# A change to a kernel

A Trainium2 kernel in raw Bass. Each change is traced through the code before it is run; then its result is given, and at the end why.

## The inputs

From the reference program:

~~~python
D_MODEL = 1024
BATCH = 1
SEQ = 512
DEPTH = 2
CHUNK = 64
ROPE_THETA = 10000.0
EPS = 1e-6
NEG = -1e30
N_BRANCH = 3
A_HEADS = 8
A_KV_HEADS = 2
A_HEAD_DIM = 64
A_WINDOW = 128
A_WIN_CHUNKS = A_WINDOW // CHUNK
A_WIDTH = A_HEADS * A_HEAD_DIM
A_KV_WIDTH = A_KV_HEADS * A_HEAD_DIM
B_HEADS = 4
B_KEY_DIM = 64
B_VAL_DIM = 128
B_GATE_RANK = 16
B_GATE_TAU = 16.0
B_KW = B_HEADS * B_KEY_DIM
B_WIDTH = B_HEADS * B_VAL_DIM
C_HEADS = 8
C_Q_RANK = 256
C_KV_RANK = 128
C_NOPE = 64
C_ROPE = 32
C_V = 64
C_WIDTH = C_HEADS * C_V
Q_BLOCK = 128
IN_SIZES = (
    A_WIDTH, A_KV_WIDTH, A_KV_WIDTH, A_WIDTH,
    B_KW, B_KW, B_WIDTH, B_GATE_RANK, B_WIDTH,
    C_Q_RANK, C_KV_RANK, C_ROPE, C_WIDTH,
    N_BRANCH * D_MODEL,
)
IN_WIDTH = sum(IN_SIZES)
kernel_name = "hybrid_swa_gla_mla_gated_merge"
_drawn_inputs = setup_inputs
def setup_inputs(seed: int = 0) -> dict:
    key = jax.random.key(seed)
    ks = jax.random.split(key, 18)
    f32 = jnp.float32
    def nrm(k, shape, scale):
        return jax.random.normal(k, shape, f32) * scale
    return {
        "x": nrm(ks[0], (BATCH, SEQ, D_MODEL), 1.0),
        "norm_g": 1.0 + nrm(ks[1], (DEPTH, D_MODEL), 0.02),
        "w_in": nrm(ks[2], (DEPTH, D_MODEL, IN_WIDTH), D_MODEL ** -0.5),
        "a_sinks": nrm(ks[3], (DEPTH, A_HEADS), 0.5),
        "w_oa": nrm(ks[4], (DEPTH, A_WIDTH, D_MODEL), A_WIDTH ** -0.5),
        "w_alpha": nrm(ks[5], (DEPTH, B_GATE_RANK, B_KW), B_GATE_RANK ** -0.5),
        "b_alpha": nrm(ks[6], (DEPTH, B_KW), 0.1),
        "b_head_g": 1.0 + nrm(ks[7], (DEPTH, B_VAL_DIM), 0.02),
        "w_ob": nrm(ks[8], (DEPTH, B_WIDTH, D_MODEL), B_WIDTH ** -0.5),
        "cq_g": 1.0 + nrm(ks[9], (DEPTH, C_Q_RANK), 0.02),
        "w_uq": nrm(ks[10], (DEPTH, C_Q_RANK, C_HEADS * (C_NOPE + C_ROPE)), C_Q_RANK ** -0.5),
        "ckv_g": 1.0 + nrm(ks[11], (DEPTH, C_KV_RANK), 0.02),
        "w_ukv": nrm(ks[12], (DEPTH, C_KV_RANK, C_HEADS * (C_NOPE + C_V)), C_KV_RANK ** -0.5),
        "w_oc": nrm(ks[13], (DEPTH, C_WIDTH, D_MODEL), C_WIDTH ** -0.5),
        "w_out": nrm(ks[14], (DEPTH, D_MODEL, D_MODEL), D_MODEL ** -0.5),
        "final_g": 1.0 + nrm(ks[15], (D_MODEL,), 0.02),
    }
def setup_inputs(seed=0):
    import zlib
    import numpy as np
    out = dict(_drawn_inputs(seed))
    spreads = {}
    factors = {'norm_g': 2.807,
     'a_sinks': 64.0,
     'b_alpha': 2.679,
     'b_head_g': 6.168,
     'cq_g': 8.0,
     'ckv_g': 8.0,
     'final_g': 8.214}
    for name, (base, spread) in spreads.items():
        noise = np.random.default_rng([zlib.crc32(name.encode()), seed]).standard_normal(out[name].shape)
        drawn = base * np.exp(spread * noise) if base else spread * noise
        out[name] = __import__('jax').numpy.asarray(drawn.astype(out[name].dtype))
    for name, factor in factors.items():
        out[name] = (out[name] * factor).astype(out[name].dtype)
    return out
~~~

## The kernel

This version passes the check below. Parts that the changes do not touch are left out, as marked.

~~~python
from contextlib import ExitStack
import numpy as np
import concourse.bass as bass
from concourse import mybir
F32 = mybir.dt.float32
F32R = mybir.dt.float32r
ALU = mybir.AluOpType
ACT = mybir.ActivationFunctionType
AX_X = mybir.AxisListType.X
DEPTH, D, S, CHUNK, P = 2, 1024, 512, 64, 128
EPS, NEG = 1e-6, -1e30
KT = D // P
TT = S // P
NC = S // CHUNK
A_HEADS, A_KV, A_DH = 8, 2, 64
GROUP = A_HEADS // A_KV
B_HEADS, B_DK, B_DV, B_RANK, B_TAU = 4, 64, 128, 16, 16.0
C_HEADS, C_QR, C_KVR, C_NOPE, C_ROPE, C_V = 8, 256, 128, 64, 32, 64
C_DH = C_NOPE + C_ROPE
A_SCALE, C_SCALE = A_DH ** -0.5, C_DH ** -0.5
BR = 512 // P
PX, PY = 0, 1
PQA = 2
PN1 = 6
PQB = 10
PCQ, PCKV = 12, 14
PN2 = 15
PG = [19, 35, 54]
PM = [23, 39, 58]
PO = [31, 50, 66]
PUKV, PUQ = 47, 48
PW = 70
PIECES = 78
RAW, HL = 3, 3
LATE = 2
WARM = 17
def outputs_of(p):
    if PN1 <= p < PN1 + 4 or PN2 <= p < PN2 + 4:
        return 0
    if any(o <= p < o + 4 for o in PO):
        return 2
    return {PUKV: 8, PUQ: 3, PUQ + 1: 3}.get(p, 1)
def first_output(p):
    return sum(outputs_of(q) for q in range(p))
def signals_before(p):
    return sum(max(outputs_of(q), 1) for q in range(p))
def gate_index(p):
    for b in range(3):
        if PG[b] <= p < PG[b] + 4:
            return b, p - PG[b]
        if PM[b] <= p < PM[b] + 8:
            return b, 4 + p - PM[b]
    return None
def make_schedule():
    todo = [("split_x", 0)]
    def piece(*ps):
        for p in ps:
            for q in range(4):
                todo.append(("quarter", 4 * p + q))
    def half(p, n):
        todo.extend(("quarter", 4 * p + 2 * n + q) for q in range(2))
    def step(*names):
        for name, i in names:
            todo.append((name, i))
# ... lines 65 to 119 left out
    step(("tanh", 11))
    def quarters(n):
        for _ in range(min(n, len(fill))):
            q = fill.pop(0)
            todo.append(("quarter", q))
            g = gate_index(q // 4)
            if q % 4 == 3 and g is not None:
                b, j = g
                todo.append(("tanh", 12 * b + j))
                if 1 <= j <= BR:
                    todo.append(("silu", BR * b + j - 1))
    fill = [4 * p + q for p in [*range(PO[0], PO[0] + 4), *range(PG[1], PG[1] + 12)] for q in range(4)]
    na = TT * A_KV
    quarters(28)
    for s in range(na + 3):
        y, last = divmod(s - 3, A_KV)
        if s >= 3:
            todo.append(("value_a", s - 3))
        if 2 <= s < na + 2:
            todo.append(("turn", s - 2))
        if s < na:
            todo.append(("score_a", s))
        quarters(1)
        if y >= 1 and last == 0:
            todo.append(("y_lo", y - 1))
        quarters(1)
        if y >= 0 and last:
            todo.append(("y_hi", y))
        quarters(1)
        if s < na:
            todo.append(("divide_a", s))
    quarters(len(fill))
    todo.append(("y_lo", TT - 1))
    piece(PUKV, PUQ, PUQ + 1, *range(PO[1], PO[1] + 4))
    fill = [4 * p + q for p in range(PG[2], PG[2] + 12) for q in range(4)]
    nc_ = TT * C_HEADS
    quarters(10)
    for i in range(nc_ + 3):
        if 2 <= i < nc_ + 2:
            todo.append(("turn", na + i - 2))
        if i < nc_:
            todo.append(("score_c", i))
        if i >= 3:
            todo.append(("value_c", i - 3))
        if i not in (12, 14):
            quarters(1)
        y, h = divmod(i - 3 + 1, C_HEADS)
        if y >= 1 and 1 <= h < 4:
            todo.append((("turn_y", "y_hi", "y_lo")[h - 1], TT + y - 1))
    quarters(1)
    todo.append(("turn_y", 2 * TT - 1))
    quarters(1)
    todo.append(("y_hi", 2 * TT - 1))
    quarters(len(fill))
    todo.append(("y_lo", 2 * TT - 1))
    piece(*range(PO[2], PO[2] + 4), *range(PW, PW + KT))
    return todo
SCHEDULE = make_schedule()
AUX = [s for s in SCHEDULE if s[0] in ("rms", "rstd_nat", "gla_gate", "gla_decay", "gla_end", "latent",
                                       "gla_norm", "turn_y")]
G_X, G_BH, G_CQ, G_CKV, SINKS = 0, 8, 9, 11, 12
PARAMS = 20
ONES, IDENT, LATER, MEMBER = 0, 128, 256, 384
CONSTS = 386
class Signal:
    def __init__(self, ctx, nc, name, per_layer, before=0):
        self.sem = ctx.enter_context(nc.semaphore(name))
        self.per_layer, self.before = per_layer, before
    def at(self, layer, n):
        assert n > 0 or self.before > 0, "a wait on a register's value needs it above zero"
        return layer * self.per_layer + (self.before + max(n, 1 - self.before))
def build_hybrid_trunk(nc, x_t, pieces, params, alpha, tables, consts, final_g, out_t, k_rope_dram, q_rope_dram):
    with ExitStack() as ctx:
        def sb(name, shape, dt=F32):
            return ctx.enter_context(nc.sbuf_tensor(name, shape, dt))
        def sig(name, per_layer, before=0):
            return Signal(ctx, nc, name, per_layer, before)
        xt = sb("xt", [P, KT, S])
        act_hi = sb("act_hi", [P, KT, S], F32R)
        act_lo = sb("act_lo", [P, KT, S], F32R)
# ... lines 200 to 215 left out
        con = sb("con", [P, CONSTS])
        par_all = sb("par_all", [P, DEPTH, PARAMS])
        par = sb("par", [P, PARAMS])
        alpha_all = sb("alpha_all", [P, DEPTH, B_HEADS * B_DK])
        w_alpha = sb("w_alpha", [P, B_HEADS * B_DK])
        fin_g = sb("fin_g", [P, KT])
# ... lines 222 to 230 left out
        recip = sb("recip", [P, A_HEADS])
        ones, ident = con[:, ONES:ONES + P], con[:, IDENT:IDENT + P]
        later, member = con[:, LATER:LATER + P], con[:, MEMBER:MEMBER + 2]
        prob, prob_t = [work[:, i, :] for i in range(3)], [work[:, 3 + i, :] for i in range(2)]
# ... lines 235 to 243 left out
        v_c = bank_a[:, 4096:6144].rearrange("p (t n) -> p t n", t=TT)
        sq = [merged[:, 0, :], merged[:, 1, :]]
        sq_sum, ln_ms, ab1, second = merged[:, 2, :], merged[:, 3, :], merged[:, 4, :], merged[:, 5, :]
        lat_rstd = merged[:, 6, :]
        state = merged[:, 0:4, :].rearrange("p a (c j v) -> p (a c) j v", c=2, j=2)
# ... lines 249 to 255 left out
        ring = [ctx.enter_context(nc.psum_tensor(f"ring{i}", [P, S], F32)) for i in range(3)]
        nat = [ctx.enter_context(nc.psum_tensor(f"nat{i}", [P, S], F32)) for i in range(4)]
        aux = ctx.enter_context(nc.psum_tensor("aux", [P, S], F32))
# ... lines 259 to 261 left out
        par_loaded, setup_loaded = sig("par_loaded", 0), sig("setup_loaded", 0)
        x_loaded = [sig(f"x_loaded{i}", 0) for i in range(KT // 2)]
        eps_set = sig("eps_set", 0)
        hi_split, lo_split = sig("hi_split", PIECES), sig("lo_split", PIECES)
# ... lines 266 to 268 left out
        x_hi, x_lo = sig("x_hi", KT), sig("x_lo", KT)
        x_sq, x_acc = sig("x_sq", KT, KT - LATE), sig("x_acc", KT, KT - LATE)
        warm_set = sig("warm_set", 0)
        act_used = sig("act_used", 3, 3)
        aux_ready, aux_free = sig("aux_ready", len(AUX)), sig("aux_free", len(AUX), 1)
        n_norms = 3 + B_HEADS
        log_set, rough_set, newton = sig("log_set", n_norms), sig("rough_set", n_norms), sig("newton", 2 * n_norms)
# ... lines 276 to 281 left out
        gla_soft = sig("gla_soft", 6)
        nat_free = sig("nat_free", 8)
        v_cleared, v_shifted = sig("v_cleared", 1), sig("v_shifted", 32)
        lat_sq, lat_acc, lat_rs = sig("lat_sq", 3), sig("lat_acc", 1), sig("lat_rs", 2)
        lat_norm, lat_hi_set, lat_lo_set = sig("lat_norm", 3), sig("lat_hi_set", 3), sig("lat_lo_set", 3)
        state_in, state_set = sig("state_in", 4), sig("state_set", 2 * NC)
        read_done, read_sq, read_rs = sig("read_done", B_HEADS), sig("read_sq", B_HEADS), sig("read_rs", B_HEADS)
        read_norm = sig("read_norm", B_HEADS)
        y_pre_set, y_hi_set, y_lo_set = sig("y_pre_set", B_HEADS), sig("y_hi_set", 12), sig("y_lo_set", 12)
        gate_tanh, silu_set = sig("gate_tanh", 36), sig("silu_set", 12)
        n_steps = TT * A_KV + TT * C_HEADS
        scores_done = sig("scores_done", n_steps)
        masked = sig("masked", A_KV + TT * C_HEADS)
        top_set = sig("top_set", 2 * TT * A_KV + TT * C_HEADS)
        neg_top_set, exp_done = sig("neg_top_set", n_steps), sig("exp_done", n_steps)
        turn_done, turn_out, value_done = (sig("turn_done", n_steps), sig("turn_out", n_steps),
                                           sig("value_done", n_steps))
        denom_set, divided = sig("denom_set", 2 * TT * A_KV + TT), sig("divided", TT * A_KV)
        o_read = sig("o_read", 2 * TT, 1)
        sink_neg = sig("sink_neg", 1)
        merged_set = sig("merged_set", 2 * KT)
        merge_hi, merge_lo = sig("merge_hi", KT), sig("merge_lo", KT)
        gained, scaled_dve, scaled_pool = sig("gained", 0), sig("scaled_dve", 0), sig("scaled_pool", 0)
        out_sent = [sig("out_sent_sp", 0), sig("out_sent_act", 0)]
        DVE_TILES = 6
        def attention_of(step):
            if step < TT * A_KV:
                return "a", step // A_KV, step % A_KV, step // A_KV
            c = step - TT * A_KV
            return "c", c // C_HEADS, c % C_HEADS, TT + c // C_HEADS
        LN_EXP = "natural_log_exp_and_others"
        SETUP = 16 * 4
        block = ctx.enter_context(nc.Block())
        @block.sync
        def _(sp):
            for i in range(RAW):
                if i == 1:
                    sp.wait_ge(x_loaded[0].sem, 16)
                sp.dma_start(raw[:, i, :], pieces[i]).then_inc(raw_loaded[i].sem, 16)
                if i == 1:
                    sp.dma_start(rope[:, :, :], tables).then_inc(setup_loaded.sem, 16)
            with sp.Fori(1, DEPTH * PIECES // RAW) as group:
                for i in range(RAW):
                    sp.wait_ge(lo_split.sem, group * RAW + (i - RAW + 1))
                    sp.dma_start(raw[:, i, :], pieces[group * RAW + i]).then_inc(raw_loaded[i].sem, 16)
            for j in range(DVE_TILES):
                sp.wait_ge(scaled_dve.sem, j + 1)
                sp.dma_start(out_t[:, j, :], gates[:, j, :]).then_inc(out_sent[0].sem, 16)
            sp.wait_ge(out_sent[0].sem, 16 * DVE_TILES)
            sp.wait_ge(out_sent[1].sem, 16 * (KT - DVE_TILES))
        @block.gpsimd
        def _(pool):
            with pool.Fori(0, DEPTH * PIECES // RAW) as group:
                for i in range(RAW):
                    pool.wait_ge(hi_split.sem, group * RAW + (i + 1))
                    nc.gpsimd.tensor_tensor(w_lo[:, i, :], raw[:, i, :], w_hi[:, i, :].bitcast(F32),
                                            ALU.subtract).then_inc(lo_split.sem, 1)
            pool.wait_ge(rstd_set.sem, rstd_set.at(DEPTH, 1))
            for j in range(DVE_TILES, KT):
                pool.wait_ge(gained.sem, j + 1)
                nc.gpsimd.tensor_tensor(gates[:, j, :], gates[:, j, :], rstd[:, :], ALU.mult).then_inc(scaled_pool.sem, 1)
        @block.tensor
        def _(pe):
            def project(layer, quarter):
# ... lines 346 to 361 left out
                else:
                    jobs = [(0, k, k) for k in range(KT)]
                lo, hi = len(jobs) * part // 4, len(jobs) * (part + 1) // 4
                for n in range(lo, hi):
                    o, k, kw = jobs[n]
                    if natural:
# ... lines 368 to 376 left out
                        ops = [(act_hi[:, k, o * P:(o + 1) * P], whi[:, wv]),
                               (act_lo[:, k, o * P:(o + 1) * P], whi[:, wv]),
                               (act_hi[:, k, o * P:(o + 1) * P], wlo[:, wv])]
                        done = n == len(jobs) - 1
                    else:
                        r = first_output(p) + o
# ... lines 383 to 418 left out
            def aux_bank(layer, u):
                pe.wait_ge(aux_free.sem, aux_free.at(layer, u))
# ... lines 421 to 425 left out
            with pe.Fori(0, DEPTH) as layer:
                u = 0
                for name, i in SCHEDULE:
# ... lines 429 to 431 left out
                    if (name, i) == ("rms", 0):
                        aux_bank(layer, u)
                        pe.wait_ge(setup_loaded.sem, SETUP)
                        pe.wait_ge(x_acc.sem, x_acc.at(layer, LATE))
                        mm = pe.matmul(aux[:, :], ones, sq_sum, start=True, stop=True)
                    elif name == "rstd_nat":
# ... lines 438 to 459 left out
                    elif name == "latent":
# ... lines 461 to 463 left out
                        else:
                            pe.wait_ge(lat_sq.sem, lat_sq.at(layer, 3))
                        mm = pe.matmul(aux[:, :], ones, sq_sum if i == 0 else sq[0], start=True, stop=True)
                    elif name == "gla_state":
                        ready, n = (nat_free, 8) if i < 2 else (state_set, 4 * (i - 1))
# ... lines 469 to 473 left out
                        for c in range(2):
                            rows = slice(CHUNK * c, CHUNK * (c + 1))
                            bank = nat[2 * (i % 2) + c]
                            for h in range(B_HEADS):
                                half = slice(64 * (h % 2), 64 * (h % 2) + 64)
                                col = (h // 2) * P
                                mm = pe.matmul(bank[half, col:col + P], k_dec[rows, i, h * B_DK:(h + 1) * B_DK],
                                               v_b[rows, i, h * B_DV:(h + 1) * B_DV], start=True, stop=True)
                        mm.then_inc(state_in.sem, 1)
                    elif name == "gla_read":
# ... lines 484 to 486 left out
                        for c in range(NC):
                            cs = slice(CHUNK * c, CHUNK * (c + 1))
                            mm = pe.matmul(nat[i][:, cs], state[half, c, i // 2, :], q_b[half, i // 2, cs],
                                           start=True, stop=True)
                        mm.then_inc(read_done.sem, 1)
                    elif name == "gla_norm":
                        aux_bank(layer, u)
                        pe.wait_ge(read_sq.sem, read_sq.at(layer, i + 1))
                        mm = pe.matmul(aux[:, :], ones, o_sq[i % 2], start=True, stop=True)
                    elif name == "score_a":
                        qt, g = divmod(i, A_KV)
# ... lines 498 to 503 left out
                        for hh in range(GROUP):
                            h = g * GROUP + hh
                            for c in range(2):
                                q0 = qt * P + c * CHUNK
                                k0, skip = (q0 - CHUNK, 0) if q0 else (0, CHUNK)
                                mm = pe.matmul(bank[c * 64:c * 64 + 64, hh * P + skip:(hh + 1) * P],
                                               q_a[:, h, q0:q0 + CHUNK],
                                               k_a[:, g, k0:q0 + CHUNK], start=True, stop=True)
                        mm.then_inc(scores_done.sem, 1)
                    elif name == "score_c":
# ... lines 514 to 520 left out
                        mm = pe.matmul(nat[i % 2][:, 0:n], q_c[0:C_DH, h, qt * P:(qt + 1) * P],
                                       k_c[0:C_DH, h, 0:n], start=True, stop=True)
                        mm.then_inc(scores_done.sem, 1)
                    elif name == "turn":
# ... lines 525 to 534 left out
                    elif name in ("value_a", "value_c"):
# ... lines 536 to 539 left out
                        if h == 0 and q_all > 0:
                            pe.wait_ge(o_read.sem, o_read.at(layer, q_all))
                        pe.wait_ge(turn_out.sem, turn_out.at(layer, step + 1))
                        pt = prob_t[step % 2]
                        if kind == "a":
                            for c in range(2):
                                for r in range(2):
                                    mm = pe.matmul(o_t[r * 64:r * 64 + 64, 2 * h:2 * h + 2, c * 64:c * 64 + 64],
                                                   (v_as, v_a)[c][:, qt, h * A_DH:(h + 1) * A_DH],
                                                   pt[:, :].rearrange("p (a r c n) -> p r c a n", a=2, r=2, c=2)[:, r, c],
                                                   start=True, stop=True)
                        else:
                            for b in range(qt + 1):
                                mm = pe.matmul(o_bank[:, h * C_V:(h + 1) * C_V], pt[:, b * P:(b + 1) * P],
                                               v_c[:, b, h * C_V:(h + 1) * C_V], start=b == 0, stop=b == qt)
                        mm.then_inc(value_done.sem, 1)
                    elif name == "turn_y":
                        aux_bank(layer, u)
                        pe.wait_ge(o_read.sem, o_read.at(layer, i + 1))
                        for f in range(BR):
                            mm = pe.transpose(aux[:, f * P:(f + 1) * P], y_nat[:, f * P:(f + 1) * P], ident)
                    if (name, i) in AUX:
                        mm.then_inc(aux_ready.sem, 1)
                        u += 1
            pe.wait_ge(x_acc.sem, x_acc.at(DEPTH, LATE))
            pe.wait_ge(aux_free.sem, aux_free.at(DEPTH, 0))
            pe.matmul(aux[:, :], ones, sq_sum, start=True, stop=True).then_inc(aux_ready.sem, 1)
        @block.scalar
        def _(act):
            def split_hi(layer, p):
                i = p % RAW
                act.wait_ge(raw_loaded[i].sem, raw_loaded[i].at(layer, 16 * (p // RAW + 1)))
                act.wait_ge(proj_done.sem, proj_done.at(layer, signals_before(p - HL + 1) if p >= HL else p - HL + 1))
                nc.scalar.activation(w_hi[:, p % HL, :], raw[:, i, :], ACT.Copy).then_inc(hi_split.sem, 1)
            def rms_of(layer, u, place, dst, n, tmp):
                act.wait_ge(aux_ready.sem, aux_ready.at(layer, u + 1))
                nc.scalar.activation(tmp, aux[:, :], ACT.Ln, scale=1.0 / n, bias=eps[:, 0:1]).then_inc(log_set.sem, 1)
                act.wait_ge(log_set.sem, log_set.at(layer, place + 1))
                nc.scalar.activation(dst, tmp, ACT.Exp, scale=-0.5).then_inc(rough_set.sem, 1)
            def square(layer, n, buffer_used=True):
                if buffer_used:
                    act.wait_ge(x_acc.sem, x_acc.at(layer, n - 2))
                nc.scalar.activation(sq[n % 2], xt[:, (n - 1 - LATE) % KT, :], ACT.Square).then_inc(x_sq.sem, 1)
            act.dma_start(par_all[:, :, :], params).then_inc(par_loaded.sem, 16)
            for j in range(KT // 2):
                act.dma_start(xt[:, 2 * j:2 * j + 2, :], x_t[:, 2 * j:2 * j + 2, :]).then_inc(x_loaded[j].sem, 16)
            act.dma_start(con[:, :], consts).then_inc(setup_loaded.sem, 16)
            act.dma_start(alpha_all[96:96 + B_RANK + 1, :, :], alpha).then_inc(setup_loaded.sem, 16)
            act.dma_start(fin_g[:, :], final_g).then_inc(setup_loaded.sem, 16)
            act.wait_ge(par_loaded.sem, 16)
            for n in range(LATE + 1, KT + 1):
                act.wait_ge(x_loaded[(n - 1 - LATE) // 2].sem, 16)
                square(-1, n, buffer_used=n > LATE + 2)
            with act.Fori(0, DEPTH) as layer:
                u = 0
                for name, i in SCHEDULE:
                    if name == "split_x":
                        nc.scalar.activation(par[:, :], par_all[:, bass.ds(layer, 1), :].rearrange("p a n -> p (a n)"),
                                             ACT.Copy).then_inc(par_set.sem, 1)
                        split_hi(layer, 0)
                        act.wait_ge(par_set.sem, par_set.at(layer, 1))
                        for j in range(KT):
                            act.wait_ge(x_loaded[j // 2].sem, 16)
                            act.wait_ge(proj_free.sem, proj_free.at(layer, j + 1 - KT))
                            if j < 6:
                                act.wait_ge(act_used.sem, act_used.at(layer, j // 2 - 2))
                            elif j == 6:
                                act.wait_ge(proj_done.sem, proj_done.at(layer, 0))
                            nc.scalar.activation(act_hi[:, j, :], xt[:, j, :], ACT.Copy,
                                                 scale=par[:, G_X + j:G_X + j + 1]).then_inc(x_hi.sem, 1)
                            if j == 2:
                                split_hi(layer, 1)
                        for n in range(1, LATE + 1):
                            square(layer, n)
                        split_hi(layer, 2)
# ... lines 615 to 618 left out
                    elif name == "quarter" and i % 4 == 3:
# ... lines 620 to 622 left out
                        if p in (PCQ, PCQ + 1, PCKV):
# ... lines 624 to 627 left out
                            elif n == 0:
                                act.wait_ge(x_acc.sem, x_acc.at(layer, LATE))
                            nc.scalar.activation(sq[n % 2], latent[:, n, :], ACT.Square).then_inc(lat_sq.sem, 1)
                        if p >= PO[2] and p < PO[2] + 4:
                            for o in range(2):
                                j = 2 * (p - PO[2]) + o
                                act.wait_ge(merged_set.sem, merged_set.at(layer, KT + j + 1))
                                nc.scalar.activation(act_hi[:, j, :], merged[:, j, :], ACT.Copy,
                                                     scale=0.5).then_inc(merge_hi.sem, 1)
                        if PW < p <= PW + KT - LATE:
                            act.wait_ge(proj_free.sem, proj_free.at(layer, first_output(p)))
                            square(layer, LATE + p - PW)
                        if p == PUKV:
                            act.wait_ge(k_rope_saved.sem, k_rope_saved.at(layer, 32))
# ... lines 642 to 672 left out
                    elif name == "gla_gate":
                        act.wait_ge(aux_ready.sem, aux_ready.at(layer, u + 1))
                        tile = soft[:, 2 * i:2 * i + 2, :].rearrange("p t n -> p (t n)")
                        nc.scalar.activation(tile, aux[:, :], ACT.Abs).then_inc(gla_soft.sem, 1)
                        act.wait_ge(gla_soft.sem, gla_soft.at(layer, 3 * i + 1))
                        nc.scalar.activation(tile, tile, ACT.Exp, scale=-1.0).then_inc(gla_soft.sem, 1)
                        act.wait_ge(gla_soft.sem, gla_soft.at(layer, 3 * i + 2))
                        nc.scalar.activation(tile, tile, ACT.Ln, bias=1.0).then_inc(gla_soft.sem, 1)
                    elif name == "gla_decay":
                        act.wait_ge(aux_ready.sem, aux_ready.at(layer, u + 1))
                        nc.scalar.activation(dec[:, 2 * i:2 * i + 2, :].rearrange("p t n -> p (t n)"), aux[:, :],
                                             ACT.Exp).then_inc(aux_free.sem, 1)
                    elif name == "gla_end":
                        act.wait_ge(aux_ready.sem, aux_ready.at(layer, u + 1))
                        nc.scalar.activation(decay[:, :], aux[:, 0:2 * NC], ACT.Exp).then_inc(aux_free.sem, 1)
                    elif name == "latent":
                        if i == 1:
# ... lines 690 to 751 left out
            for j in range(KT):
                act.wait_ge(proj_free.sem, proj_free.at(DEPTH, j + 1 - KT))
                if j >= KT - LATE:
                    square(DEPTH, j - (KT - LATE) + 1)
                nc.scalar.activation(gates[:, j, :], xt[:, j, :], ACT.Copy,
                                     scale=fin_g[:, j:j + 1]).then_inc(gained.sem, 1)
            rms_of(DEPTH, 0, 0, rstd[:, :], D, ln_ms)
            for j in range(DVE_TILES, KT):
                act.wait_ge(scaled_pool.sem, j - DVE_TILES + 1)
                act.dma_start(out_t[:, j, :], gates[:, j, :]).then_inc(out_sent[1].sem, 16)
        @block.vector
        def _(dve):
            def add_square(layer, n):
                dve.wait_ge(x_sq.sem, x_sq.at(layer, n))
                if n == LATE + 1:
                    nc.vector.tensor_copy(sq_sum, sq[n % 2]).then_inc(x_acc.sem, 1)
                else:
                    dve.wait_ge(x_acc.sem, x_acc.at(layer, n - 1))
                    nc.vector.tensor_tensor(sq_sum, sq_sum, sq[n % 2], ALU.add).then_inc(x_acc.sem, 1)
            def refine(layer, u, place, y, n):
                dve.wait_ge(rough_set.sem, rough_set.at(layer, place + 1))
                nc.vector.tensor_tensor(y_nat[:, :], y, y, ALU.mult).then_inc(newton.sem, 1)
                dve.wait_ge(newton.sem, newton.at(layer, 2 * place + 1))
                nc.vector.scalar_tensor_tensor(y_nat[:, :], aux[:, :], n * EPS, y_nat[:, :], ALU.add,
                                               ALU.mult).then_inc(aux_free.sem, 1)
                dve.wait_ge(aux_free.sem, aux_free.at(layer, u + 1))
                nc.vector.tensor_scalar(y_nat[:, :], y_nat[:, :], -0.5 / n, 1.5, ALU.mult,
                                        ALU.add).then_inc(newton.sem, 1)
                dve.wait_ge(newton.sem, newton.at(layer, 2 * place + 2))
                return nc.vector.tensor_tensor(y, y_nat[:, :], y, ALU.mult)
            def rotary_products(layer, before, first, second_half, cos, sin, rows, last_reader=None):
                if before:
                    dve.wait_ge(rope_out.sem, rope_out.at(layer, before))
                ops = [(0, first, cos), (1, second_half, sin), (2, second_half, cos), (3, first, sin)]
                for n, (slot, half, table) in enumerate(ops):
                    last = nc.vector.tensor_tensor(work[rows, slot, :], half, table, ALU.mult)
                    last.then_inc(rope_prod.sem, 1)
            def evacuated(layer, p, n=1):
                dve.wait_ge(proj_done.sem, proj_done.at(layer, signals_before(p) + n))
            def gate_branch(layer, i, bank):
                dve.wait_ge(silu_set.sem, silu_set.at(layer, BR * (2 + i // TT)))
                if i > 0:
                    dve.wait_ge(y_lo_set.sem, y_lo_set.at(layer, BR + i))
                ts = slice((i % TT) * P, (i % TT + 1) * P)
                return nc.vector.tensor_tensor(y_pre[:, :].rearrange("p (f n) -> p f n", f=BR),
                                               bank[:, :].rearrange("p (f n) -> p f n", f=BR),
                                               gates[:, 0:BR, ts], ALU.mult)
            nc.vector.memset(o_rstd, 0.0).then_inc(warm_set.sem, 1)
            nc.vector.memset(eps[:, :], EPS).then_inc(eps_set.sem, 1)
            for free in (proj_free, aux_free, o_read):
                dve.sem_inc(free.sem, free.before)
            for n in range(LATE + 1, KT + 1):
                add_square(-1, n)
            with dve.Fori(0, DEPTH) as layer:
                u = 0
                for name, i in SCHEDULE:
                    if name == "split_x":
                        for j in range(KT):
                            dve.wait_ge(x_hi.sem, x_hi.at(layer, j + 1))
                            nc.vector.scalar_tensor_tensor(act_lo[:, j, :], xt[:, j, :], par[:, G_X + j:G_X + j + 1],
                                                           act_hi[:, j, :].bitcast(F32), ALU.mult,
                                                           ALU.subtract).then_inc(x_lo.sem, 1)
                        for n in range(1, LATE + 1):
                            add_square(layer, n)
                        nc.vector.tensor_scalar(neg_sink[:, :], par[:, SINKS:SINKS + A_HEADS], -1.0, None,
                                                ALU.mult).then_inc(sink_neg.sem, 1)
                        nc.vector.memset(ab1[96:128, :], 1.0).then_inc(ones_row.sem, 1)
                        nc.vector.memset(v_as[0:64, 0, :], 0.0).then_inc(v_cleared.sem, 1)
                    elif name == "rms":
                        refine(layer, u, 0, rstd[:, :], D).then_inc(rstd_set.sem, 1)
                        dve.wait_ge(rstd_set.sem, rstd_set.at(layer, 1))
                        dve.wait_ge(setup_loaded.sem, SETUP)
                        nc.vector.tensor_tensor(cos_r, rope[:, 0, :], rstd[:, :], ALU.mult).then_inc(rope_scaled.sem, 1)
                        nc.vector.tensor_tensor(sin_r, rope[:, 1, :], rstd[:, :], ALU.mult).then_inc(rope_scaled.sem, 1)
                    elif name == "rope_k":
                        dve.wait_ge(rope_scaled.sem, rope_scaled.at(layer, 2))
                        evacuated(layer, PY)
# ... lines 829 to 850 left out
                    elif name == "rstd_nat":
                        dve.wait_ge(aux_ready.sem, aux_ready.at(layer, u + 1))
                        nc.vector.tensor_copy(rstd_nat[:, :], aux[:, :].rearrange("p (t n) -> p t n", t=TT)[:, :, 0]
                                              ).then_inc(aux_free.sem, 1)
                    elif name == "gla_gate":
                        dve.wait_ge(gla_soft.sem, gla_soft.at(layer, 3 * i + 3))
                        nc.vector.scalar_tensor_tensor(
                            log_a[:, 2 * i:2 * i + 2, :].rearrange("p t n -> p (t n)"), aux[:, :], 0.0,
                            soft[:, 2 * i:2 * i + 2, :].rearrange("p t n -> p (t n)"), ALU.min,
                            ALU.subtract).then_inc(aux_free.sem, 1)
# ... lines 861 to 906 left out
                    elif name in ("score_a", "score_c"):
# ... lines 908 to 912 left out
                        if kind == "a":
# ... lines 914 to 917 left out
                            nc.vector.tensor_reduce(top[:, par2, :], sc, AX_X, ALU.max,
                                                    negate=True).then_inc(top_set.sem, 1)
                            dve.wait_ge(top_set.sem, top_set.at(layer, 2 * step + 1))
                            heads = slice(h * GROUP, (h + 1) * GROUP)
# ... lines 922 to 927 left out
                        else:
# ... lines 929 to 931 left out
                            nc.vector.tensor_reduce(top[:, par2, 0:1], bank[:, 0:n], AX_X, ALU.max,
                                                    negate=True).then_inc(top_set.sem, 1)
                            dve.wait_ge(top_set.sem, top_set.at(layer, 2 * TT * A_KV + i + 1))
                            nc.vector.tensor_scalar(neg_top[:, par2, 0:1], top[:, par2, 0:1], C_SCALE, None,
                                                    ALU.mult).then_inc(neg_top_set.sem, 1)
                    elif name == "turn_y":
                        dve.wait_ge(aux_ready.sem, aux_ready.at(layer, u + 1))
                        gate_branch(layer, i, aux).then_inc(aux_free.sem, 1)
                    elif name == "divide_a":
                        dve.wait_ge(exp_done.sem, exp_done.at(layer, i + 1))
# ... lines 942 to 957 left out
                    elif name in ("value_a", "value_c"):
# ... lines 959 to 963 left out
                        elif kind == "c" and h == C_HEADS - 1:
# ... lines 965 to 967 left out
                            if qt > 0:
                                v = AUX.index(("turn_y", q_all - 1))
                                dve.wait_ge(aux_ready.sem, aux_ready.at(layer, v + 1))
                            nc.vector.tensor_tensor(y_nat[:, :].rearrange("p (h n) -> p h n", h=C_HEADS),
                                                    o_bank[:, :].rearrange("p (h n) -> p h n", h=C_HEADS),
                                                    recip[:, :].unsqueeze(2).broadcast_to([P, C_HEADS, C_V]),
                                                    ALU.mult).then_inc(o_read.sem, 1)
                    elif name == "quarter" and i % 4 == 3:
# ... lines 976 to 1021 left out
                        elif PCQ <= p <= PCKV:
# ... lines 1023 to 1025 left out
                            if p == PCQ + 1:
                                dve.wait_ge(lat_sq.sem, lat_sq.at(layer, 2))
                                nc.vector.tensor_tensor(sq_sum, sq[0], sq[1], ALU.add).then_inc(lat_acc.sem, 1)
                        elif p in range(PO[0], PO[0] + 4) or p in range(PO[1], PO[1] + 4) or p in range(PO[2], PO[2] + 4):
                            b = [o <= p < o + 4 for o in PO].index(True)
                            for o in range(2):
                                j = 2 * (p - PO[b]) + o
                                evacuated(layer, p, o + 1)
                                z = ring[(first_output(p) + o) % 3][:, :]
                                dve.wait_ge(gate_tanh.sem, gate_tanh.at(layer, 12 * b + 4 + j + 1))
                                tile = gates[:, 4 + j, :]
                                nc.vector.scalar_tensor_tensor(merged[:, j, :] if b == 0 else tile, tile, 1.0, z,
                                                               ALU.add, ALU.mult).then_inc(proj_free.sem, 1)
                                dve.wait_ge(proj_free.sem, proj_free.at(layer, first_output(p) + o + 1))
                                if b > 0:
                                    nc.vector.tensor_tensor(merged[:, j, :], merged[:, j, :], tile,
                                                            ALU.add).then_inc(merged_set.sem, 1)
                            if b == 2:
# ... lines 1044 to 1066 left out
                                cos, sin = rope[:, 2, :], rope[:, 3, :]
                                nc.vector.tensor_tensor(work[:, 0, :], ra, cos, ALU.mult).then_inc(rope_prod.sem, 1)
                                nc.vector.tensor_tensor(work[:, 3, :], ra, sin, ALU.mult).then_inc(proj_free.sem, 1)
                                nc.vector.tensor_tensor(work[:, 1, :], rb, sin, ALU.mult).then_inc(rope_prod.sem, 1)
                                nc.vector.tensor_tensor(work[:, 2, :], rb, cos, ALU.mult).then_inc(proj_free.sem, 1)
                                dve.wait_ge(proj_free.sem, proj_free.at(layer, f + 2))
                                nc.vector.tensor_tensor(work[:, 0, :], work[:, 0, :], work[:, 1, :],
                                                        ALU.subtract).then_inc(rope_out.sem, 1)
                                nc.vector.tensor_tensor(work[:, 2, :], work[:, 2, :], work[:, 3, :],
                                                        ALU.add).then_inc(rope_out.sem, 1)
                            for o in ((2,) if p == PUQ else (0, 1, 2)):
                                evacuated(layer, p, o + 1)
                                r = ring[(first_output(p) + o) % 3]
                                h = 0 if p == PUQ else 2 * (o + 1)
                                nc.vector.tensor_copy(q_c[0:64, h, :], r[0:64, :])
                                nc.vector.tensor_copy(q_c[0:64, h + 1, :], r[64:128, :]).then_inc(proj_free.sem, 1)
                        elif p >= PW:
                            evacuated(layer, p)
                            nc.vector.tensor_tensor(xt[:, p - PW, :], xt[:, p - PW, :], res,
                                                    ALU.add).then_inc(proj_free.sem, 1)
                            if PW < p <= PW + KT - LATE:
                                add_square(layer, LATE + p - PW)
                    if (name, i) in AUX:
                        u += 1
            for n in range(1, LATE + 1):
                add_square(DEPTH, n)
            refine(DEPTH, 0, 0, rstd[:, :], D).then_inc(rstd_set.sem, 1)
            dve.wait_ge(rstd_set.sem, rstd_set.at(DEPTH, 1))
            for j in range(DVE_TILES):
                dve.wait_ge(gained.sem, j + 1)
                nc.vector.tensor_tensor(gates[:, j, :], gates[:, j, :], rstd[:, :], ALU.mult).then_inc(scaled_dve.sem, 1)
def pack_pieces(w_in, w_oa, w_ob, w_oc, w_uq, w_ukv, w_out):
    off = dict(zip(("qa", "ka", "va", "ga", "qb", "kb", "vb", "ab", "gb", "cq", "ckv", "kr", "gc", "mg"),
                   np.cumsum([0, 512, 128, 128, 512, 256, 256, 512, 16, 512, 256, 128, 32, 512])))
    out = np.zeros((DEPTH, PIECES, P, 1024), w_in.dtype)
    def put(layer, p, w, cols, tiles=None):
        w = w[:, cols].reshape(-1, P, len(cols))
        w = w if tiles is None else w[tiles]
        out[layer, p, :, :w.shape[0] * w.shape[2]] = w.transpose(1, 0, 2).reshape(P, -1)
    for l in range(DEPTH):
        w = w_in[l]
        for p, half in ((PX, 0), (PY, 1)):
            ka = [off["ka"] + 64 * g + 32 * half + r for g in range(A_KV) for r in range(32)]
            kr = [off["kr"] + 16 * half + r for r in range(16)]
            tile = out[l, p].reshape(P, KT, P)
            src = w.reshape(KT, P, -1).transpose(1, 0, 2)
            tile[:, :, 0:64] = src[:, :, ka]
            tile[:, :, 64:80] = src[:, :, kr]
            if half == 0:
                tile[:, :, 96:112] = src[:, :, off["ab"]:off["ab"] + B_RANK]
        for n in range(2):
            for half in range(2):
# ... lines 1119 to 1143 left out
        for n in range(KT):
            put(l, PW + n, w_out[l], list(range(P * n, P * n + P)))
    return out.reshape(DEPTH * PIECES, P, 1024)
def rotary_tables():
    out = np.zeros((P, 4, S), np.float32)
    pos = np.arange(S, dtype=np.float32)
    for n, dim in enumerate((A_DH, C_ROPE)):
        inv = (10000.0 ** (-np.arange(0, dim, 2) / dim)).astype(np.float32)
        ang = (inv[:, None] * pos[None, :]).astype(np.float32)
        reps = P // len(inv)
        out[:, 2 * n] = np.tile(np.cos(ang), (reps, 1))
        out[:, 2 * n + 1] = np.tile(np.sin(ang), (reps, 1))
    return out
def constant_table():
    t = np.arange(P)
    same = t[:, None] // CHUNK == t[None, :] // CHUNK
    out = np.zeros((P, CONSTS), np.float32)
    out[:, ONES:ONES + P] = 1.0
    out[:, IDENT:IDENT + P] = np.eye(P)
    out[:, LATER:LATER + P] = (same & (t[:, None] > t[None, :])) / B_TAU
    out[:, MEMBER:MEMBER + 2] = (t[:, None] // CHUNK == np.arange(2)[None, :]) / B_TAU
    return out
def kernel(x, norm_g, w_in, a_sinks, w_oa, w_alpha, b_alpha, b_head_g, w_ob, cq_g, w_uq, ckv_g, w_ukv, w_oc, w_out,
# ... lines 1167 to 1169 left out
    (x, norm_g, w_in, a_sinks, w_oa, w_alpha, b_alpha, b_head_g, w_ob, cq_g, w_uq, ckv_g, w_ukv, w_oc, w_out,
     final_g) = (np.asarray(a) for a in (x, norm_g, w_in, a_sinks, w_oa, w_alpha, b_alpha, b_head_g, w_ob, cq_g, w_uq,
                                         ckv_g, w_ukv, w_oc, w_out, final_g))
    params = np.zeros((P, DEPTH, PARAMS), x.dtype)
    for l in range(DEPTH):
        params[:, l, G_X:G_X + KT] = norm_g[l].reshape(KT, P).T
        params[:, l, G_BH] = b_head_g[l]
# ... lines 1177 to 1189 left out
    aps = [nc.dram_tensor(name, a.shape, mybir.dt.from_np(a.dtype), kind="ExternalInput").ap()
           for name, a in arrays.items()]
    out_t = nc.dram_tensor("out_t", (P, KT, S), F32, kind="ExternalOutput").ap()
    k_rope_dram = nc.dram_tensor("k_rope_dram", (C_ROPE, S), F32, kind="Internal").ap()
    q_rope_dram = nc.dram_tensor("q_rope_dram", (2, P, S), F32, kind="Internal").ap()
# ... lines 1195 to 1199 left out
~~~

## The check

Each version is built for the chip and then run in the instruction-level simulator with its race detector on. The run must end, and the outputs must be finite and agree with the reference within bounds. A version can fail by a data race, a semaphore race, a deadlock, NaN or inf, wrong values, a read of memory that it has not written, or a refusal by the build. The simulator fills memory that was never written with NaN and refuses most reads of bytes that still belong to an earlier tile.

## Change 1, to the kernel above

~~~diff
--- before.py
+++ after.py
@@ -303,6 +303,7 @@
         merge_hi, merge_lo = sig("merge_hi", KT), sig("merge_lo", KT)
         gained, scaled_dve, scaled_pool = sig("gained", 0), sig("scaled_dve", 0), sig("scaled_pool", 0)
         out_sent = [sig("out_sent_sp", 0), sig("out_sent_act", 0)]
+        ACT_TILES = 4
         DVE_TILES = 6
         def attention_of(step):
             if step < TT * A_KV:
@@ -587,7 +588,7 @@
             act.dma_start(alpha_all[96:96 + B_RANK + 1, :, :], alpha).then_inc(setup_loaded.sem, 16)
             act.dma_start(fin_g[:, :], final_g).then_inc(setup_loaded.sem, 16)
             act.wait_ge(par_loaded.sem, 16)
-            for n in range(LATE + 1, KT + 1):
+            for n in range(LATE + 1, LATE + 1 + ACT_TILES):
                 act.wait_ge(x_loaded[(n - 1 - LATE) // 2].sem, 16)
                 square(-1, n, buffer_used=n > LATE + 2)
             with act.Fori(0, DEPTH) as layer:
@@ -801,6 +802,11 @@
             for free in (proj_free, aux_free, o_read):
                 dve.sem_inc(free.sem, free.before)
             for n in range(LATE + 1, KT + 1):
+                tile = n - 1 - LATE
+                if tile >= ACT_TILES:
+                    dve.wait_ge(x_loaded[tile // 2].sem, 16)
+                    dve.wait_ge(x_acc.sem, x_acc.at(-1, n - 2))
+                    nc.vector.tensor_tensor(sq[n % 2], xt[:, tile, :], xt[:, tile, :], ALU.mult).then_inc(x_sq.sem, 1)
                 add_square(-1, n)
             with dve.Fori(0, DEPTH) as layer:
                 u = 0
~~~

### Trace

1. The diff, hunk by hunk.
 - Hunk 1 adds the Python constant `ACT_TILES = 4` beside `DVE_TILES`.
 - Hunk 2 shortens ScalarE's pre-loop squares from n = 3..8 to `range(LATE + 1, LATE + 1 + ACT_TILES)`, n = 3..6, which are tiles 0..3 of `xt`. It touches `sq`, `x_sq` and `x_acc`.
 - Hunk 3 makes VectorE square tiles 4 and 5 (n = 7, 8) into `sq[n % 2]`, waiting on `x_loaded[2]` and `x_acc` and incrementing `x_sq`.

2. Values of the semaphores. `x_sq` and `x_acc` have per_layer 8 and before 6, so `at(-1, n)` = -8 + 6 + n = n - 2 for n = 3..8, that is 1..6. For layer 0, `at(0, 1)` = 7 and `at(0, 2)` = 8. Before the change ScalarE alone raised `x_sq`; six increments came before the loop. Now it raises four and VectorE two, so the total is still 6. No later threshold shifts, and a deadlock from a missing count is excluded.

3. Is the new operand legal, and is it written? `tensor_tensor` takes two fp32 SBUF inputs, both `xt[:, tile, :]`, which start at the same partition, and writes `merged[:, 0 or 1, :]`. Tiles 4 and 5 arrive by `xt[:, 2 * j:2 * j + 2, :]` with j = 2, and VectorE waits for `x_loaded[2]` to reach 16. The Trainium skill's DMA page says that only the full 16 means all data landed, and this semaphore serves one DMA. The read is covered.

4. Is the `sq` buffer free? At n = 7 VectorE writes `sq[1]`, last read by the add of n = 5; the wait is `x_acc` >= `at(-1, 5)` = 3, which that add supplies. At n = 8 it writes `sq[0]`, last read by n = 6; the wait is 4. Neither overwrites an unread square.

5. First trips of VectorE's loop. n = 3 waits `x_sq` >= 1 and copies; n = 4, 5, 6 wait 2, 3, 4 and add. Only ScalarE's four pre-loop squares precede, so these waits have one source. At n = 7, VectorE has already passed `x_sq` >= 4; its own square makes 5, and the add waits for 5. Could ScalarE supply that fifth increment instead? Its next square is `square(0, 1)`, which waits `x_acc.at(0, -1)` = 6 - 1 = 5, the value that the add of n = 7 itself produces. That increment cannot come early.

6. n = 8 by the same test. VectorE waits `x_acc` >= 4, issues the square into `sq[0]` with an increment, and `add_square(-1, 8)` waits `x_sq` >= 6. When the add of n = 7 completes, `x_acc` is 5 and `x_sq` is 5. From then on ScalarE's `square(0, 1)` has its `x_acc` condition too. It writes `sq[1]` and increments `x_sq`. Either this increment or VectorE's own for n = 8 can carry 5 to 6.

7. Does something else hold ScalarE back? Before `square(0, 1)`, `split_x` waits on `x_loaded`, `par_set`, `proj_free.at(0, j - 7)`, `act_used`, `proj_done` and, in `split_hi`, `raw_loaded`. `proj_free` at most needs its initial count, given by `dve.sem_inc(free.sem, free.before)` ahead of the squares. The initial increments of `act_used` and `proj_done` are in left-out lines; no printed line ties them to VectorE's n = 8 square. `x_loaded[3]` at j = 6 is a DMA and makes ScalarE probably later in time, but it orders nothing against VectorE.

8. Consequence. If ScalarE's increment arrives first, `add_square(-1, 8)` passes its wait while the square of tile 5 may still be in flight. The Trainium skill's VectorE page warns that the drain does not make a same-engine read after write safe, so issue order is no cover for `sq[0]`. In the old code ScalarE's increments were one in-order sequence, so value 6 always meant the sixth square.

9. Remaining places. `square(0, 2)` waits `x_acc` >= 6, after the add of n = 8, so it is ordered. In later layers only ScalarE increments `x_sq`. Write of `sq[1]` by `square(0, 1)` follows the add of n = 7, its last reader, so no data clash appears there.

10. Weighing. Counts, buffers and operands hold. The single fault is the wait for 6 at n = 8, which two unordered increments from different engines can meet; the ambiguity exists on the dependency graph even where timing favours VectorE. Forecast: the race detector reports a semaphore race on `x_sq`, ahead of any possible stale read of `sq[0]`.

Verdict before the run: it fails with a semaphore race (chance of passing: 12 in 100).

### Result

The version failed with a semaphore race.

~~~text
SemaphoreRace: Activation (I-3506) increments semaphore 117:x_sq from 6 to 7 and is not ordered after DVE (I-4787)'s wait for it >= 6, which can be met by DVE (I-4785) (incremented it to 6) and also by this update: on hardware the wait may pass after either.
~~~

## Trying a fix

Steps 5 to 7 found this: Activation's 6 to 7 is `square(0, 1)`, DVE's wait for 6 is `add_square(-1, 8)`, and I-4785 is likely DVE's square n = 8. The repair orders `square(0, 1)` after that wait, so its `x_acc` threshold becomes 6.

~~~diff
--- before.py
+++ after.py
@@ -580,5 +580,5 @@
             def square(layer, n, buffer_used=True):
                 if buffer_used:
-                    act.wait_ge(x_acc.sem, x_acc.at(layer, n - 2))
+                    act.wait_ge(x_acc.sem, x_acc.at(layer, max(n - 2, 0)))
                 nc.scalar.activation(sq[n % 2], xt[:, (n - 1 - LATE) % KT, :], ACT.Square).then_inc(x_sq.sem, 1)
             act.dma_start(par_all[:, :, :], params).then_inc(par_loaded.sem, 16)
~~~

Only n = 1 changes: its threshold rises by one to the last add of the previous layer, 6 before layer 0. That add follows DVE's wait, so ScalarE's increment does too. No count moves. A deadlock is the new risk, but `square(layer, 2)` already waits for the same value, and nothing between the two squares supplies that add. A fault in left-out lines, hidden by the first, remains possible but unlikely. Chance of passing: 92 in 100.

The patched version passed the check.

The pass confirms that the raised threshold orders ScalarE's increment after VectorE's wait; it was not run on a chip. The patch cures the fault and keeps the squares moved to VectorE. It gives up the overlap of `square(0, 1)` with the add of n = 8, also at `square(DEPTH, 1)` after the loop, where only ScalarE raises `x_sq`.

## Why change 1 failed

The message reports that ScalarE's increment is not ordered after VectorE's wait for `x_sq` >= 6. An increment that a wait does not count is safe when it is ordered after the wait, or after the increments that the wait counted. The increment of `square(0, 1)` was ordered after neither the wait nor VectorE's square of n = 8, because it waited only for the add of n = 7. Before the change ScalarE alone raised `x_sq`, in its own order, so the sixth increment was always the sixth square.

A chip could be harmed (not run): with the wait passed early, the add may read the tail of `sq[0]` stale.

The trace in hindsight. Step 6 decided the case and holds: the add of n = 7 frees ScalarE's next square beside VectorE's square of n = 8.

Step 7 rested partly on left-out lines for the initial counts of `act_used` and `proj_done`. The failing run settles that doubt: nothing there ordered the increment after the wait. Step 8's stale read of `sq[0]` is a consequence that no run showed. Step 9 already held the key to the repair: `square(0, 2)` is ordered because it waits for 6, and the patched version gives `square(0, 1)` the same threshold.

To carry over. When part of a loop's increments of a counted semaphore moves to a second engine, check for each wait whether the first engine's next increment can come before the moved one. Equal totals and free buffers do not show it.
